# A change to a kernel

A Trainium2 kernel in raw Bass. Each change is traced through the code before it is run; then its result is given, and at the end why.

## The inputs

From the reference program:

~~~python
D_MODEL = 1024
BATCH = 1
SEQ = 256
DEPTH = 2
GRID_W = 64
CTX_LEN = 256
D_MIX = D_MODEL
HEAD_DIM = 64
CONV_CH = D_MIX // 4
CONV_K = 3
ATT_HEADS = D_MIX // 2 // HEAD_DIM
ATT_KV_HEADS = 2
ATT_GROUP = ATT_HEADS // ATT_KV_HEADS
WINDOW = 128
BLOCK = 128
GLA_HEADS = D_MIX // 4 // HEAD_DIM
GLA_DK = HEAD_DIM
GLA_DV = HEAD_DIM
GLA_RANK = 16
GLA_NORMALIZER = 16.0
GLA_CHUNK = 32
D_FF = ((8 * D_MODEL + 3 * 256 - 1) // (3 * 256)) * 256
N_MOD = 6
ROPE_BASE = 10000.0
EPS = 1e-6
COL_SIZES = (CONV_CH, CONV_CH, CONV_CH,
             ATT_HEADS * HEAD_DIM, ATT_KV_HEADS * HEAD_DIM, ATT_KV_HEADS * HEAD_DIM,
             GLA_HEADS * GLA_DK, GLA_HEADS * GLA_DK, GLA_HEADS * GLA_DV, GLA_HEADS * GLA_DV,
             2 * GLA_RANK)
N_IN = sum(COL_SIZES)
COL_SPLITS = tuple(int(v) for v in np.cumsum(COL_SIZES)[:-1])
N_MEM = 256
MLSTM_HEADS = 4
MLSTM_HEAD_DIM = D_MODEL // 16
MLSTM_WIDTH = MLSTM_HEADS * MLSTM_HEAD_DIM
MLSTM_CHUNK = 64
MLSTM_CONV = 4
def setup_inputs(seed=0):
    out = dict(first_inputs(seed))
    for name, value in second_inputs(seed + 1).items():
        if name != "x":
            out[name + "_2"] = value
    return out
def setup_inputs(seed=0):
    import zlib
    import numpy as np
    out = dict(_drawn_inputs(seed))
    spreads = {}
    factors = {'attn_sink': 3.886,
     'gla_norm_g': 3.989,
     'mlstm_b_i_2': 51.435,
     'conf_ln_b_2': 3.094,
     'norm_xattn_w_2': 3.54,
     'norm_final_w_2': 8.481,
     'mlstm_norm_w_2': 3.621}
    for name, (base, spread) in spreads.items():
        noise = np.random.default_rng([zlib.crc32(name.encode()), seed]).standard_normal(out[name].shape)
        drawn = base * np.exp(spread * noise) if base else spread * noise
        out[name] = __import__('jax').numpy.asarray(drawn.astype(out[name].dtype))
    for name, factor in factors.items():
        out[name] = (out[name] * factor).astype(out[name].dtype)
    return out
~~~

## The kernel

This version passes the check below. Parts that the changes do not touch are left out, as marked.

~~~python
from contextlib import ExitStack
import numpy as np
import concourse.bass as bass
from concourse import mybir
F32 = mybir.dt.float32
F32R = mybir.dt.float32r
U8 = mybir.dt.uint8
ALU = mybir.AluOpType
ACT = mybir.ActivationFunctionType
AX = mybir.AxisListType
P = 128
D = 1024
KT = D // P
T = 256
# ... lines 15 to 33 left out
    at, n = {}, 0
    for layer in range(DEPTH):
# ... lines 36 to 38 left out
    for layer in range(DEPTH):
# ... lines 40 to 43 left out
        at[name, 0] = (n, n + width)
# ... lines 45 to 57 left out
CONV_AT = 7
TAPS = 31
FIRST_SPLITS = (IN_SPLITS, 2 * IN_SPLITS + 4 + 2 * FFN_PIECES)
def stream_kinds():
    return (["mod"] * EARLY + ["split"] * FIRST_SPLITS[0] + ["mod"] * WINDOWS[0]
            + ["split"] * (FIRST_SPLITS[1] - FIRST_SPLITS[0]) + ["mod"] * WINDOWS[1]
            + ["split"] * (4 + FFN_PIECES + CONV_AT) + ["conv"] + ["split"] * (13 - CONV_AT + 12 + FFN_PIECES + CONV_AT) + ["conv"])
def split_place(s):
    kinds = stream_kinds()
    at = [n for n, kind in enumerate(kinds) if kind == "split"]
    return at[s] if s < len(at) else s - len(at) + len(kinds)
def build(nc, A, y_out):
    with ExitStack() as ctx:
# ... lines 71 to 110 left out
        def v(name, layer=0, lo=0, hi=None):
# ... lines 112 to 118 left out
        def await_next(e, name, n=1):
            k = seen[e.engine, name] = seen.get((e.engine, name), 0) + n
            e.wait_ge(sem(name), k)
# ... lines 122 to 137 left out
        splits, wanted = {}, {}
# ... lines 139 to 150 left out
        def split_ahead(e, who, more=1, it=0, upto=None):
            wanted[who] = wanted.get(who, AHEAD) + more
            end = wanted[who] if upto is None else min(wanted[who], upto)
            for s in range(splits.get(who, 0), end):
                n = split_place(s)
                raw, hi, lo = ring[:, n % SLOTS, :], ring_hi[:, s % SPLITS, :], ring_lo[:, n % SLOTS, :]
                if who == "act":
                    e.wait_ge(sem(f"piece_in_{n % SLOTS}"), 16 * (n // SLOTS + 1) + it * (16 * LOOP // SLOTS))
                    if s >= SPLITS:
                        e.wait_ge(sem("piece_used"), split_place(s - SPLITS) + 1 + it * LOOP)
                    e.activation(hi, raw, ACT.Copy).then_inc(sem("piece_rounded"), 1)
                else:
                    e.wait_ge(sem("piece_rounded"), s + 1 + it * LOOP)
                    e.tensor_tensor(lo, raw, hi.bitcast(F32), ALU.subtract).then_inc(sem("piece_split"), 1)
            splits[who] = end
# ... lines 166 to 172 left out
            return ins
        def whose(g, who):
            if isinstance(who, list):
                return who[g]
            return who or ("act" if g % 2 == 0 else "dve")
        def pe_products(pe, groups, ready, who=None, late=None, at=range(4), inside=lambda k: None, before=lambda g: None):
            counts = {"act": base(pe, "product_out_act"), "dve": base(pe, "product_out_dve")}
            ends, weights = [], []
            front = min(4, len(groups))
            def term(g, k):
                terms, rows_, n, _, _ = groups[g]
                stationary, moving = terms[k]
                hi, lo = weights[g]
                for i, (w, a) in enumerate(((hi, 0), (hi, 1), (lo, 0))):
                    last = k == len(terms) - 1 and i == 2
                    mm(pe, bank[at[g % 4]][:, 0:n], stationary(w, a), moving(w, a), start=k == 0 and i == 0, stop=last,
                       last_of=f"product_in_{whose(g, who)}" if last else None)
                if k == len(terms) - 1 and (g + 1 == len(groups) or groups[g + 1][4] == "new"):
                    stream["release"] = True
            for g, group in enumerate(groups):
                w = whose(g, who)
                counts[w] += 1
                ends.append((w, counts[w]))
                if g >= 4:
                    pe.wait_ge(sem(f"product_out_{ends[g - 4][0]}"), ends[g - 4][1])
                    before(g)
                weights.append(piece_slot(pe) if group[4] == "new" else weights[-1])
                if g < front - 1:
                    continue
                for k in range(len(group[0])):
                    if g == front - 1:
                        inside(k)
# ... lines 205 to 212 stand in the diff
        def take_products(e, me, groups, who=None, between=lambda g: None, upto=None, at=range(4)):
            for g, (_, rows_, n, evs, held) in enumerate(groups):
                if held == "new":
                    split_ahead(e, me, upto=upto)
                if whose(g, who) != me:
                    advance(e, f"product_out_{whose(g, who)}", 1)
                    between(g)
                    continue
                await_next(e, f"product_in_{me}")
                for ev in evs:
                    if ev[0] == "copy":
                        _, out, scale, a, b = ev
                        src = bank[at[g % 4]][0:rows_, a:b]
                        if me == "act":
                            ins = e.activation(out, src, ACT.Copy, scale=scale)
                        elif scale == 1.0:
                            ins = e.tensor_copy(out, src)
                        else:
                            ins = e.tensor_scalar(out, src, scale, None, ALU.mult)
                    elif ev[0] == "rows":
                        _, out, a, b = ev
                        ins = e.tensor_copy(out, bank[at[g % 4]][a:b, 0:n])
                    elif ev[0] == "function":
                        ins = e.activation(ev[1], bank[at[g % 4]][:, 0:n], ev[2])
                    elif ev[0] == "gated":
                        _, out, gate, count = ev
                        e.wait_ge(sem("product_out_act"), count)
                        ins = e.tensor_tensor(out, bank[at[g % 4]][:, 0:n], gate, ALU.mult)
                    else:
                        _, x, gain, a, b = ev
                        ins = e.scalar_tensor_tensor(x, bank[at[g % 4]][0:rows_, a:b], gain, x, ALU.mult, ALU.add)
                ins.then_inc(sem(f"product_out_{me}"), 1)
                between(g)
# ... lines 246 to 251 left out
        def feature_major(outs, a, b, scale=1.0, rows_=P):
            res = []
            for c, out in enumerate(outs):
                terms = [((lambda w, _, k=k, c=c: w[:, k * 256 + c * P:k * 256 + (c + 1) * P]),
                          (lambda _, p, k=k: h(p, k, a, b))) for k in range(KT)]
                res.append((terms, rows_, b - a, copy(out, b - a, scale), "new" if c == 0 else "same"))
            return res
# ... lines 259 to 272 left out
        def pe_mean(pe, b, tiles, n0, n1, last_of="mean_square"):
            sq = base(pe, "squared")
            for k in tiles:
                if k == tiles[0]:
                    await_next(pe, "squares_summed")
                else:
                    pe.wait_ge(sem("squared"), sq + k + 1)
                mm(pe, bank[b][:, n0:n1], const("mean"), hT[:, k, n0:n1], start=k == tiles[0], stop=k == tiles[-1],
                   last_of=last_of if k == tiles[-1] else None)
            advance(pe, "squared", KT)
# ... lines 283 to 312 left out
        def act_rms(act, b, n0, n1):
            await_next(act, "mean_square")
            rs = mixT[:, 0, n0:n1]
            link(act, act.activation(rs, bank[b][:, n0:n1], ACT.Ln, bias=EPS))
            act.activation(rs, rs, ACT.Exp, scale=-0.5).then_inc(sem("inverse_rms"), 1)
# ... lines 318 to 342 left out
        def dve_apply(dve, segments):
            for k in range(KT):
                dve_norm_tile(dve, segments, k)
                if k:
                    dve_rest_tile(dve, segments, k - 1, "h_split")
            dve_rest_tile(dve, segments, KT - 1, "h_split")
# ... lines 349 to 353 left out
        def dve_later_half(dve, segment, first):
            def step(g):
                if first <= g < first + KT:
                    dve_norm_tile(dve, [segment], g - first)
                if first < g <= first + KT:
                    dve_rest_tile(dve, [segment], g - first - 1, "late_split")
# ... lines 360 to 399 left out
        def pe_ffn(pe, run, off=0, ready="h_split", between=lambda f: None):
# ... lines 401 to 434 left out
        def act_ffn(act, run, off, gains=None, between=lambda f: None):
            act.preload_act_table_set("silu_and_others")
            for f in range(FT + 1):
                if f < FT:
                    split_ahead(act, "act")
# ... lines 440 to 449 left out
            for j in range(FT // 2):
                split_ahead(act, "act")
# ... lines 452 to 456 left out
        def dve_ffn(dve, run, off, gains, upto=4, n1=None, between=lambda f: None):
            n1 = off + T if n1 is None else n1
            for f in range(FT + 1):
                if f < FT:
                    split_ahead(dve, "dve")
# ... lines 462 to 469 left out
            for j in range(FT // 2):
                split_ahead(dve, "dve")
# ... lines 472 to 650 left out
        def b1_groups(layer):
            n = 2 * T if layer == 0 else T
            zt = lambda i, b=n: Zt[:, i, 0:b]
            g = []
            for j, tiles in enumerate(((0, 1), (2, 3), (4, 5))):
                g += feature_major([zt(i) for i in tiles], 0, n)
            for tiles in ((6, 7), (8, 9)):
                g += feature_major([zt(i) for i in tiles], 0, n, HD ** -0.5)
            for terms, rows_, width, _, held in feature_major([None], 0, 2 * T):
                g.append((terms, rows_, width, [("rows", lrT(d), 32 * d, 32 * d + 16) for d in range(2)], held))
            g += feature_major([zt(10, 2 * T), zt(18, 2 * T)], 0, 2 * T)
            g += feature_major([zt(11), zt(12)], 0, n, HD ** -0.5)
            g += feature_major([zt(13, 2 * T), zt(14, 2 * T)], 0, 2 * T)
            for out, (terms, rows_, width, _, held) in zip((zt(15), zt(16)), feature_major([None, None], 0, n)):
                g.append((terms, rows_, width, [("function", out, ACT.Silu)], held))
            g += token_major([tok[:, t * 384 + P:(t + 1) * 384] for t in range(4)])
            return g
        B1_WHO = ([("act", "dve")[g % 2] for g in range(10)] + ["dve"] + [("act", "dve")[g % 2] for g in range(6)]
# ... lines 669 to 1078 left out
        def act_gla_out(act, layer):
            split_ahead(act, "act", 0)
# ... lines 1081 to 1089 left out
        def dve_gla_out(dve, layer):
# ... lines 1091 to 1100 left out
            split_ahead(dve, "dve", -1)
# ... lines 1102 to 1105 left out
            split_ahead(dve, "dve", 1)
# ... lines 1107 to 1174 left out
        def z2(i):
            return Zt[:, i, 0:T]
        def b2_groups(layer):
            g = feature_major([z2(8), z2(9)], 0, T)
            g += feature_major([z2(6), z2(7)], 0, T)
            for c in range(2):
                terms, rows_, n, _, held = g[c]
                g[c] = (terms, rows_, n, [("function", z2(8 + c), ACT.Sigmoid)], held)
                terms, rows_, n, _, held = g[2 + c]
                g[2 + c] = (terms, rows_, n, [("gated", CP[:, c, 30:30 + T], z2(8 + c), act_outs[layer] + c + 1)], held)
            g += feature_major([UP[:, 0, 3:259], UP[:, 1, 3:259]], 0, T)
            g += feature_major([UP[:, 2, 3:259], UP[:, 3, 3:259]], 0, T)
            g += token_major([SG[:, t, :] for t in range(2)], n=16)
            g += token_major([tok[:, t * 768:t * 768 + 256] for t in range(2)])
            for out, (terms, rows_, n, _, held) in zip((z2(4), z2(5)), feature_major([None, None], 0, T)):
                g.append((terms, rows_, n, [("function", out, ACT.Sigmoid)], held))
            for j in range(2):
                g += feature_major([z2(10 + 2 * j), z2(11 + 2 * j)], 0, T, HD ** -0.5)
            for j in range(2):
                g += feature_major([z2(14 + 2 * j), z2(15 + 2 * j)], 0, T)
# ... lines 1195 to 1201 left out
        def pe_mixer(pe, layer):
            def step(g):
# ... lines 1204 to 1219 left out
                if g == MEANS:
                    await_next(pe, "conv_out", 2)
                    for c in range(2):
                        mm(pe, bank[6][:, 0:T], const("mean"), z2(6 + c), start=c == 0, stop=c == 1,
                           last_of="ln_mean" if c == 1 else None)
                if g == VARS:
                    for c in range(2):
                        await_next(pe, "ln_squared")
                        mm(pe, bank[7][:, 0:T], const("mean"), z2(8 + c), start=c == 0, stop=c == 1,
                           last_of="ln_var" if c == 1 else None)
            return step
        def act_mixer(act, layer):
            def step(g):
# ... lines 1233 to 1236 left out
                if g == CONV:
                    for c in range(2):
                        await_next(act, "conv_sums")
                        act.activation(z2(6 + c), bank[5][:, c * T:(c + 1) * T], ACT.Identity,
                                       bias=v("c_conv_b", layer, c, c + 1)).then_inc(sem("conv_out"), 1)
                if g == MEANS + 1:
                    for c in range(2):
                        await_next(act, "ln_centred")
                        act.activation(z2(8 + c), z2(6 + c), ACT.Square).then_inc(sem("ln_squared"), 1)
# ... lines 1246 to 1249 left out
                if g == UNITS:
                    for c in range(4):
                        await_next(act, "m_conv")
                        act.activation(z2(c), z2(c), ACT.Silu)
                    for c in range(2):
                        await_next(act, "ln_scaled")
                        act.activation(mixT[:, 2 + c, 0:T], z2(6 + c), ACT.Silu, bias=v("ln_b", layer, c, c + 1))\
# ... lines 1257 to 1260 left out
        def dve_mixer(dve, layer):
            z, t = SG[:, :, 4:16], sc[:, 0:24].rearrange("p (t c) -> p t c", t=2)
            def step(g):
# ... lines 1264 to 1274 left out
                if 6 <= g < 10:
# ... lines 1276 to 1278 left out
                    link(dve, dve.tensor_scalar(z2(c), UP[:, c, 0:T], w[0], v("m_conv_b", layer, c, c + 1),
                                                ALU.mult, ALU.add))
                    for j in range(1, 4):
                        ins = dve.scalar_tensor_tensor(z2(c), UP[:, c, j:j + T], w[j], z2(c), ALU.mult, ALU.add)
# ... lines 1283 to 1300 left out
                if g == MEANS + 1:
# ... lines 1302 to 1305 left out
                    for c in range(2):
                        dve.scalar_tensor_tensor(z2(6 + c), bank[6][:, 0:T], -4.0, z2(6 + c), ALU.mult, ALU.add)\
# ... lines 1308 to 1311 left out
                if g == VARS + 2:
                    await_next(dve, "ln_centred", 2)
                    await_next(dve, "ln_rms")
                    for c in range(2):
                        dve.scalar_tensor_tensor(z2(6 + c), z2(6 + c), v("ln_w", layer, c, c + 1), rms2(0),
# ... lines 1317 to 1368 left out
                if i in (2, 3):
                    dve_split_mix(dve, (i,), T)
                c = (i - 7) // 2
                if i % 2 == 1 and 0 <= c < 4:
                    dve_split_mix(dve, (4 + c,), T)
            return step
        def act_m_square(act, layer, c):
            act.wait_ge(sem("heads_out"), heads_before[layer] + 10 + 2 * c)
            act.activation(z2(8 + c), z2(6 + c), ACT.Square).then_inc(sem("m_squared"), 1)
        def pe_m_means(pe):
            for c in range(2):
                await_next(pe, "m_squared")
                mm(pe, bank[2 + c][:, 0:T], const("head_mean"), z2(8 + c), start=True, stop=True, last_of="m_mean_square")
        def act_m_norm(act, layer):
            act_m_square(act, layer, 1)
            act.preload_act_table_set("natural_log")
            await_next(act, "m_mean_square", 2)
            both = Zt[:, 12:14, T:2 * T]
            link(act, act.activation(both, psum[:, 2:4, 0:T], ACT.Ln, bias=EPS))
            act.activation(both, both, ACT.Exp, scale=-0.5).then_inc(sem("m_rms"), 1)
            for c in range(2):
                await_next(act, "m_normed")
                act_split_mix(act, (c,), T)
        def dve_m_norm(dve, layer):
            await_next(dve, "m_rms")
            for c in range(2):
                link(dve, dve.scalar_tensor_tensor(z2(6 + c), z2(6 + c), v("m_norm", layer, c, c + 1), rms2(c),
                                                   ALU.mult, ALU.mult))
                dve.tensor_tensor(mixT[:, c, 0:T], z2(6 + c), z2(4 + c), ALU.mult).then_inc(sem("m_normed"), 1)
            await_next(dve, "m_normed", 2)
            dve_split_mix(dve, (0, 1), T)
# ... lines 1400 to 1411 stand in the diff
                         v=[[tok[:, t * 768 + h * P:t * 768 + (h + 1) * P] for t in range(2)]] * 2,
                         place=[(slice(0, P), slice(q * P, (q + 1) * P)) for q in range(TT)],
                         out=mixT[:, h, 0:T]) for h in range(4)]
        LG = sc[:, 0:16].rearrange("p (t e) -> p t e", t=2)
        RK = sc[:, 16:32].rearrange("p (t e) -> p t e", t=2)
        EX = sc[:, 32:48].rearrange("p (t e) -> p t e", t=2)
        TOP = sc[:, 48:50].rearrange("p (t e) -> p t e", t=2)
        CMP = mixT[:, 0, 0:128].rearrange("p (t i j) -> p t i j", t=2, i=N_EXP)
        EQ = mixT[:, 1, 0:16].rearrange("p (t e) -> p t e", t=2)
        POS = sc[:, 52:72].rearrange("p (t e) -> p t e", t=2)
        GT = sc[:, 72:92].rearrange("p (t e) -> p t e", t=2)
        g_tok = [mix_lo[:, at:at + 2, :].rearrange("p a b -> p (a b)") for at in (4, 6, 0, 2)]
        y_e = Z[:, 7680:8704]
        silu_b = [Z[:, 8704 + i * 256:8960 + i * 256] for i in range(2)]
        hid_tok = [Z[:, 9216 + i * 256:9472 + i * 256] for i in range(2)]
        place_w = [Z[:, 9728 + i * 256:9984 + i * 256] for i in range(2)]
        select_w = Z[:, 10240:10496].rearrange("p (t n) -> p t n", t=2)
        select = Zr[:, 10496:11008].rearrange("p (t u n) -> p t u n", t=2, u=2)
        g_part = [a_hi[:, 4 * i:4 * i + 4, :].rearrange("p a b -> p (a b)") for i in range(2)]
        g_sums = [psum[:, 6:8, :].rearrange("p a b -> p (a b)"), psum[:, 0:2, :].rearrange("p a b -> p (a b)")]
        def hid_e(f, part):
            return Zr[:, (2 * f + part) * P:(2 * f + part + 1) * P]
        def router_groups():
            return token_major([LG[:, t, :] for t in range(2)], n=N_EXP)
        def dve_router(dve):
            for t in range(2):
                ins = dve.tensor_tensor(CMP[:, t], LG[:, t].unsqueeze(1).to_broadcast([P, N_EXP, N_EXP]),
                                        LG[:, t].unsqueeze(2).to_broadcast([P, N_EXP, N_EXP]), ALU.is_gt)
            dve.tensor_reduce(TOP[:, :, 0], LG[:, :, :], AX.X, ALU.max)
            link(dve, dve.tensor_copy(EX[:, :, :], LG[:, :, :]))
            link(dve, dve.tensor_reduce(RK[:, :, :], CMP[:, :, :, :], AX.X, ALU.add))
            for j in range(N_EXP - 1):
# ... lines 1444 to 1598 left out
        def act_expert(act, pre, r, i, it, pair):
            for j in range(PAIRS + 1):
                if j < PAIRS:
                    split_ahead(act, "act", 2, it=it)
# ... lines 1603 to 1608 left out
                else:
                    split_ahead(act, "act", it=it)
# ... lines 1611 to 1615 left out
            for j in range(PAIRS):
                if j:
                    split_ahead(act, "act", it=it)
# ... lines 1619 to 1624 left out
        def dve_expert(dve, pre, r, i, it, pair, following):
            for j in range(PAIRS + 1):
                if j < PAIRS:
                    split_ahead(dve, "dve", 2, it=it)
# ... lines 1629 to 1635 left out
                else:
                    split_ahead(dve, "dve", it=it)
# ... lines 1638 to 1644 left out
            for j in range(PAIRS):
                if j:
                    split_ahead(dve, "dve", it=it)
# ... lines 1648 to 1666 left out
        def act_experts(act, pre, first):
            n0, w0 = splits["act"], wanted["act"]
# ... lines 1669 to 1678 left out
            splits["act"], wanted["act"] = n0, w0
        def dve_experts(dve, pre, first):
            n0, w0 = splits["dve"], wanted["dve"]
# ... lines 1682 to 1692 left out
            splits["dve"], wanted["dve"] = n0, w0
# ... lines 1694 to 1754 left out
        def dve_split_mem(dve, layer, tiles):
            for k in tiles:
                await_next(dve, "mem_rounded")
                dve.scalar_tensor_tensor(h_lo[:, k, T:2 * T], xT[:, k, T:2 * T], v("norm_mem", layer, k, k + 1),
                                         a_hi[:, k, T:2 * T].bitcast(F32), ALU.mult, ALU.subtract)\
                   .then_inc(sem("late_split"), 1)
# ... lines 1761 to 1777 left out
                if n >= SLOTS:
                    sp.wait_ge(sem("piece_used"), n - SLOTS + 1)
                load(n, n % SLOTS)
                if n == EARLY:
                    sp.dma_start(cst[:, N_FIRST:N_CONST], A["constants"][:, N_FIRST:N_CONST]).then_inc(sem("rest_in"), 16)
                    sp.dma_start(Z[:, 0:LEVELS * P], A["level_masks"]).then_inc(sem("rest_in"), 16)
                    sp.dma_start(gate_w[:, :, :], A["gate_w"]).then_inc(sem("rest_in"), 16)
            rounds = n_pieces // SLOTS
            with sp.Fori(2, rounds, 1) as r:
                for s in range(SLOTS):
                    sp.wait_ge(sem("piece_used"), (r - 1) * SLOTS + s + 1)
                    load(r * SLOTS + s, s)
            for s in range(n_pieces % SLOTS):
                sp.wait_ge(sem("piece_used"), (rounds - 1) * SLOTS + s + 1)
                load(rounds * SLOTS + s, s)
            sp.wait_ge(sem("phase_dve"), EXPERT_PHASES)
            with sp.If(sp.value_load(overflow[0:1, 0:1], min_val=0, max_val=1) > 0):
                again = N_EXP * FFN_PIECES
                with sp.Fori(0, again // SLOTS, 1) as r:
                    for s in range(SLOTS):
                        sp.wait_ge(sem("piece_used"), n_pieces + r * SLOTS + s - SLOTS + 1)
                        load(r * SLOTS + (n_pieces + s - again), (n_pieces + s) % SLOTS)
                sp.wait_ge(sem("y_ready"), 4)
            sp.nop()
            for half in range(2):
                sp.wait_ge(sem("y_ready"), half + 1)
                tiles = slice(4 * half, 4 * half + 4)
                sp.dma_start(y_out[:, tiles, :], hT[:, tiles, 0:T]).then_inc(sem("y_stored"), 16)
            sp.wait_ge(sem("y_stored"), 32)
        @block.tensor
        def _(pe):
            for layer in range(DEPTH):
# ... lines 1810 to 1816 stand in the diff
                phase_end(pe)
                pe_gla_levels(pe, layer)
                pe_gla_out(pe, layer)
                pe_products(pe, out_groups(range(KT), n, gate_gain(layer, 0), 2), "mix_split", "dve", at=OUT_BANKS,
                            inside=lambda k: pe_head_means(pe, layer) if k == 1 else None)
                pe_mean(pe, 5, (5, 6, 7), 0, n)
                pe_ffn(pe, 2 * layer, between=(lambda f: pe_mem_mean(pe, f)) if layer else lambda f: None)
                if layer == 0:
                    pe_ffn(pe, 1, T, "late_split")
                    pe_mean(pe, 0, (7,), 0, T, None)
                    pe_mean(pe, 0, (3, 4, 5, 6, 7), T, 2 * T)
                else:
                    pe_mean(pe, 4, (3, 4, 5, 6, 7), 0, 2 * T, "two_means")
            for layer in range(DEPTH):
                pe_products(pe, b2_groups(layer), "h_split", B2_WHO, before=pe_mixer(pe, layer))
                phase_end(pe)
                heads_before[layer] = base(pe, "heads_out")
                pe_attention(pe, fox_pairs() + mlstm_pairs())
                pe.wait_ge(sem("neg_max"), base(pe, "neg_max"))
# ... lines 1836 to 1843 stand in the diff
                pe_products(pe, out_groups(range(4), T, one, 4), "mix_split", "dve")
                pe_mean(pe, 4, (5, 6, 7), 0, T)
                if layer == 0:
                    pe_ffn(pe, 3)
                    pe_mean(pe, 4, (3, 4, 5, 6, 7), 0, T)
                else:
                    pe_products(pe, router_groups(), "h_split")
                    phase_end(pe)
                    pe_router(pe)
                    pe_experts(pe, "e", 0)
                    pe_last_norm(pe, "e")
                    phase_end(pe)
                    with pe.If(pe.value_load(overflow[0:1, 0:1], min_val=0, max_val=1) > 0):
                        pe_experts(pe, "o", N_EXP // 2)
                        pe_last_norm(pe, "o")
                    pe.nop()
        @block.scalar
        def _(act):
            for layer in range(DEPTH):
                n = 2 * T if layer == 0 else T
                if layer == 0:
                    act_first(act)
                act_rms(act, 0, 0, 2 * T)
                if layer == 0:
                    act_apply(act, [b1_segment(0, 0, 0), b1_segment(0, 0, 1)])
                else:
                    act_apply(act, [b1_segment(1, 0, 0)])
                in_outs[layer] = base(act, "product_in_act")
                later = act_later_half(act, b1_segment(1, 0, 1), 0) if layer else lambda g: None
                steps = act_in_steps(act, layer)
                take_products(act, "act", b1_groups(layer), B1_WHO, lambda g: (later(g), steps(g)), FIRST_SPLITS[layer])
                phase_end(act)
                act_attention(act, b1_pairs(layer), act_mod_heads(act, layer))
                phase_end(act)
                act_gla_levels(act, layer)
                act_gla_out(act, layer)
                act_gla_norm(act, layer)
                square = act_square_residual(n)
                take_products(act, "act", out_groups(range(KT), n, gate_gain(layer, 0), 2), "dve", lambda g: square(act, g),
                              at=OUT_BANKS)
                act_rms(act, 5, 0, n)
                act_apply(act, [b1_segment(layer, 1, 0)])
                if layer == 0:
                    act_ffn(act, 0, 0, between=act_later_half(act, b1_segment(0, 1, 1), 3))
                    act_ffn(act, 1, T)
                else:
                    act_ffn(act, 2, 0, lambda k: v("final1", 0, k, k + 1), lambda f: act_mem_root(act, f))
            for layer in range(DEPTH):
                if layer == 0:
                    act_two_norms(act)
                    act_apply(act, [two_segment])
                else:
                    act_rms(act, 4, 0, T)
                    act_apply(act, [b2_segment("norm_mix", 1)])
                act_outs[layer] = base(act, "product_in_act")
                take_products(act, "act", b2_groups(layer), B2_WHO, act_mixer(act, layer))
                phase_end(act)
                act_attention(act, fox_pairs() + mlstm_pairs(), act_mix_step(act, layer))
                act_m_norm(act, layer)
# ... lines 1903 to 1911 stand in the diff
                act_split_mix(act, range(4), T)
                square = act_square_residual(T)
                take_products(act, "act", out_groups(range(4), T, one, 4), "dve", lambda g: square(act, g))
                act_rms(act, 4, 0, T)
                act_apply(act, [b2_segment("norm_ffn", layer)])
                if layer == 0:
                    act_ffn(act, 3, 0)
                else:
                    take_products(act, "act", router_groups())
                    phase_end(act)
                    act_router(act)
                    act_experts(act, "e", 0)
                    act_last_norm(act, "e")
                    phase_end(act)
                    with act.If(act.value_load(overflow[0:1, 0:1], min_val=0, max_val=1) > 0):
                        act_experts(act, "o", N_EXP // 2)
                        act_last_norm(act, "o")
                    act.nop()
        @block.vector
        def _(dve):
            for layer in range(DEPTH):
                n = 2 * T if layer == 0 else T
                if layer == 0:
                    dve_first(dve)
                await_next(dve, "inverse_rms")
                if layer == 0:
                    dve_apply(dve, [b1_segment(0, 0, 0), b1_segment(0, 0, 1)])
                else:
                    dve_apply(dve, [b1_segment(1, 0, 0)])
                if layer == 0:
                    dve.wait_ge(sem("rest_in"), 48)
# ... lines 1943 to 1945 left out
                steps = dve_in_steps(dve, layer)
                take_products(dve, "dve", b1_groups(layer), B1_WHO, lambda g: (later(g), steps(g)), FIRST_SPLITS[layer])
                phase_end(dve)
                dve_attention(dve, b1_pairs(layer))
                phase_end(dve)
                dve_gla_levels(dve, layer)
                dve_gla_out(dve, layer)
                dve_gla_norm(dve, layer)
                total = dve_sum_residual(n)
                take_products(dve, "dve", out_groups(range(KT), n, gate_gain(layer, 0), 2), "dve", lambda g: total(dve, g),
                              at=OUT_BANKS)
                await_next(dve, "inverse_rms")
                dve_apply(dve, [b1_segment(layer, 1, 0)])
                if layer == 0:
                    dve_ffn(dve, 0, 0, lambda q: gate_gain(0, 1)(q, 0), KT,
                            between=dve_later_half(dve, b1_segment(0, 1, 1), 3))
                    dve_ffn(dve, 1, T, lambda q: gate_gain(0, 1)(q, 1))
                else:
                    dve_ffn(dve, 2, 0, lambda q: gate_gain(1, 1)(q, 0), n1=2 * T, between=lambda f: dve_mem_norm(dve, f))
            for layer in range(DEPTH):
                if layer == 0:
                    dve_two_norms(dve)
                    await_next(dve, "inverse_rms")
                    dve_apply(dve, [two_segment])
                    dve_first_normed(dve)
                else:
                    await_next(dve, "inverse_rms")
                    dve_apply(dve, [b2_segment("norm_mix", 1)])
                take_products(dve, "dve", b2_groups(layer), B2_WHO, dve_mixer(dve, layer))
                phase_end(dve)
                dve_attention(dve, fox_pairs() + mlstm_pairs(), dve_mix_step(dve, layer))
                dve_m_norm(dve, layer)
# ... lines 1978 to 1986 stand in the diff
                dve_split_mix(dve, range(4), T)
                total = dve_sum_residual(T)
                take_products(dve, "dve", out_groups(range(4), T, one, 4), "dve", lambda g: total(dve, g))
                await_next(dve, "inverse_rms")
                dve_apply(dve, [b2_segment("norm_ffn", layer)])
                if layer == 0:
                    dve_ffn(dve, 3, 0, lambda q: 1.0)
                else:
                    take_products(dve, "dve", router_groups())
                    phase_end(dve)
                    dve_router(dve)
                    dve_experts(dve, "e", 0)
                    dve_last_norm(dve, "e")
                    phase_end(dve)
                    with dve.If(dve.value_load(overflow[0:1, 0:1], min_val=0, max_val=1) > 0):
                        link(dve, dve.tensor_scalar(POS[:, :, :], POS[:, :, :], -float(P), None, ALU.add))
                        dve.memset(place_w[1], 0.0)
                        dve_experts(dve, "o", N_EXP // 2)
                        dve_last_norm(dve, "o")
                    dve.nop()
        @block.gpsimd
        def _(pool):
            for layer in range(DEPTH):
                pool_sinks(pool, b1_pairs(layer), layer * B1_PHASES // DEPTH + 1)
            pool.dma_start(xT[:, :, T:2 * T], A["memT"]).then_inc(sem("mem_in"), 16)
            for layer in range(DEPTH):
                pool.wait_ge(sem("product_out_dve"), gated_outs[layer])
                for shift in range(4):
                    for q in range(4):
                        pool.dma_start(CPS[32 * shift:32 * shift + 32, :, q, :],
                                       CP[32 * q:32 * q + 32, :, shift:shift + 284]).then_inc(sem("shifted"), 16)
EXPERT_PHASES = 12
# ... lines 2019 to 2039 left out
    after = np.where(r[None, :] >= r[:, None], 0.0, NEG)
# ... lines 2041 to 2057 left out
def by_columns(w, width=256):
    k, n = w.shape
    return w.reshape(k // P, P, n // width, width).transpose(2, 1, 0, 3).reshape(-1, P, PIECE)
# ... lines 2061 to 2069 left out
def conv_piece(w):
    out = np.zeros((4, 32, 2, 4, 8, 32), np.float32)
    for tap in range(TAPS):
        for ch in range(32):
            out[tap % 4, ch, :, :, tap // 4, ch] = w[tap].reshape(2, 4, 32)[:, :, ch]
    return out.reshape(1, P, PIECE)
def columns(x, tile=P):
    x = np.asarray(x)
    return x.reshape(-1, P).T
def rows(x):
    x = np.asarray(x).reshape(1, -1)
    return np.broadcast_to(x, (P, x.shape[1]))
def kernel(**inputs):
    import concourse.bacc as bacc
    from concourse.bass_utils import run_bass_kernel_spmd
    i = {k: np.asarray(a) for k, a in inputs.items()}
    pieces = []
    mods = np.concatenate([by_columns(i["w_mod"][l]) for l in range(DEPTH)], 0)
    heads = np.array([64 * h + k for t in range(4) for h in (t, t + 4) for k in range(64)])
    for l in range(DEPTH):
        w = i["w_in"][l]
        none = np.zeros((D, 224), np.float32)
        w = np.concatenate([w[:, 0:768], w[:, 768:1280][:, heads], w[:, 2560:2576], none[:, 0:16], w[:, 2576:2592], none[:, 16:], w[:, 1280:2048], w[:, 2304:2560],
                            w[:, 2048:2304]], 1)
        out = i["w_out"][l]
        out = np.concatenate([out[0:256], out[256:768][heads], out[768:]], 0)
        if l == 0:
            pieces += [mods[0:EARLY], by_columns(w), mods[EARLY:EARLY + MOD_PIECES], by_columns(out)]
        else:
            pieces += [by_columns(w), mods[EARLY + MOD_PIECES:], by_columns(out)]
        for _ in range(2 if l == 0 else 1):
            pieces += ffn_pieces(i["w_up"][l][:, 0:FF], i["w_up"][l][:, FF:2 * FF], i["w_down"][l])
    for l in range(DEPTH):
        w = i["w_in_2"][l]
# ... lines 2104 to 2111 stand in the diff
            pieces.append(by_columns(np.concatenate([i["router_w_2"][0], np.zeros((D, 248), np.float32)], 1)))
            for e in range(N_EXP):
                pieces += expert_pieces(i["moe_w_gate_2"][0, e], i["moe_w_up_2"][0, e], i["moe_w_down_2"][0, e])
    pieces.append(pieces[-2 * N_EXP][0:AHEAD])
    vec = np.zeros((P, N_VEC), np.float32)
    def put(name, layer, cols):
        a, b = VEC[name, layer]
        vec[:, a:b] = cols
    for l in range(DEPTH):
        put("b_mod", l, columns(i["b_mod"][l]))
        put("norm1", l, columns(i["norm1_g"][l]))
        put("norm2", l, columns(i["norm2_g"][l]))
        put("conv_w", l, columns(i["conv_w"][l]))
        put("sink", l, rows(i["attn_sink"][l]))
        put("gla_g", l, columns(np.concatenate([i["gla_norm_g"][l], i["gla_norm_g"][l]])))
        put("norm_mix", l, columns(i["norm_mix_w_2"][l]))
        put("m_conv_w", l, columns(i["mlstm_conv_w_2"][l]))
        put("m_conv_b", l, columns(i["mlstm_conv_b_2"][l]))
        put("gate_b", l, rows(np.concatenate([i["mlstm_b_i_2"][l], i["mlstm_b_f_2"][l], i["fox_b_f_2"][l]])))
        put("m_norm", l, columns(i["mlstm_norm_w_2"][l]))
        put("c_conv_b", l, columns(i["conf_conv_b_2"][l]))
        put("ln_w", l, columns(i["conf_ln_w_2"][l]))
        put("ln_b", l, columns(i["conf_ln_b_2"][l]))
        put("norm_x", l, columns(i["norm_xattn_w_2"][l]))
        put("norm_mem", l, columns(i["norm_mem_w_2"][l]))
        put("norm_ffn", l, columns(i["norm_ffn_w_2"][l]))
    put("final1", 0, columns(i["final_norm_g"]))
    put("final2", 0, columns(i["norm_final_w_2"]))
    c_both = np.stack([columns(i["c"][0]), columns(i["c_ctx"])], 2).reshape(P, 16)
    gate_w = np.zeros((64, DEPTH, 256), np.float32)
    for d in range(2):
        gate_w[32 * d:32 * d + 16] = i["gla_gate_w"][:, d].transpose(1, 0, 2)
# ... lines 2144 to 2147 left out
    arrays = dict(
        stream=np.concatenate(pieces, 0), xT=turned(i["x"][0]), ctxT=turned(i["ctx"][0]), memT=turned(i["mem_2"][0]),
# ... lines 2150 to 2159 left out
~~~

## The check

Each version is built for the chip and then run in the instruction-level simulator with its race detector on. The run must end, and the outputs must be finite and agree with the reference within bounds. A version can fail by a data race, a semaphore race, a deadlock, NaN or inf, wrong values, a read of memory that it has not written, or a refusal by the build. The simulator fills memory that was never written with NaN and refuses most reads of bytes that still belong to an earlier tile. The race detector takes semaphore waits and drains, with what follows from them, as order. Queue order serves between TensorE's matmuls and transposes, except in the row-tile case below; on another engine it does not order a compute instruction's write after an earlier compute instruction's read, whatever the distance. It also counts as data races, when nothing orders them, two engines on one PSUM bank and 32-partition quadrant, reads included; two matmuls from different row tiles of one tiling mode into one bank and quadrant; and two Pool instructions in which different Q7 cores both read or both write the same 16 partitions, the cores being counted from each operand's start partition. A wait on an engine's compute instruction covers its earlier compute instructions. Most reads of SBUF or PSUM bytes last written under another tensor's name are refused, padding included.

## Change 1, to the kernel above

~~~diff
--- before.py
+++ after.py
@@ -205,8 +205,8 @@
                         await_next(pe, ready)
                         for first in range(g):
                             term(first, k)
-                    if late and g == late:
-                        await_next(pe, "late_split")
+                    if late and g == late[0]:
+                        await_next(pe, late[1])
                     term(g, k)
             for w, k in counts.items():
                 seen[pe.engine, f"product_out_{w}"] = k
@@ -1400,12 +1400,13 @@
         def x_groups(layer):
             g = []
             for j in range(2):
-                g += feature_major([z2(2 * j), z2(2 * j + 1)], 0, T, float(P) ** -0.5)
-            for j in range(2):
                 g += feature_major([z2(4 + 2 * j), z2(5 + 2 * j)], T, 2 * T)
             for j in range(2):
                 g += token_major([tok[:, t * 768 + 256 * j:t * 768 + 256 * (j + 1)] for t in range(2)], 2)
+            for j in range(2):
+                g += feature_major([z2(2 * j), z2(2 * j + 1)], 0, T, float(P) ** -0.5)
             return g
+        X_BANKS, X_QUERIES, X_MEAN = (2, 3, 4, 5), 8, 0
         def x_pairs():
             return [dict(apart=None, nk=T, mask=const("masks", 128, 384), init=[3 * NEG] * 2, sinks=None,
                          scores=[[(Zt[:, h, q * P:(q + 1) * P], z2(4 + h), T)] for q in range(TT)],
@@ -1810,7 +1811,7 @@
                 n = 2 * T if layer == 0 else T
                 if layer == 0:
                     pe_first(pe)
-                pe_products(pe, b1_groups(layer), "h_split", B1_WHO, late=10 if layer else None,
+                pe_products(pe, b1_groups(layer), "h_split", B1_WHO, late=(10, "late_split") if layer else None,
                             before=pe_in_steps(pe, layer))
                 phase_end(pe)
                 pe_attention(pe, b1_pairs(layer), pe_mod_heads(pe, layer))
@@ -1836,8 +1837,8 @@
                 pe.wait_ge(sem("scores_read"), base(pe, "scores_read"))
                 pe_products(pe, out_groups(MIXER_TILES, T, one, 2), "mix_split", "dve", at=MIXER_BANKS,
                             inside=lambda k: pe_m_means(pe) if k == 2 else None)
-                pe_mean(pe, 4, (5, 6, 7), 0, T)
-                pe_products(pe, x_groups(layer), "h_split", late=4)
+                pe_products(pe, x_groups(layer), "late_split", late=(X_QUERIES, "h_split"), at=X_BANKS,
+                            inside=lambda k: pe_mean(pe, X_MEAN, (5, 6, 7), 0, T) if k == 2 else None)
                 phase_end(pe)
                 pe_attention(pe, x_pairs())
                 phase_end(pe)
@@ -1903,9 +1904,11 @@
                 square = act_square_residual(T)
                 take_products(act, "act", out_groups(MIXER_TILES, T, one, 2), "dve", lambda g: square(act, g),
                               at=MIXER_BANKS)
-                act_rms(act, 4, 0, T)
+                split_ahead(act, "act", 1)
+                act_rms(act, X_MEAN, 0, T)
                 act_apply(act, [b2_segment("norm_x", layer)])
-                take_products(act, "act", x_groups(layer))
+                split_ahead(act, "act", -1)
+                take_products(act, "act", x_groups(layer), at=X_BANKS)
                 phase_end(act)
                 act_attention(act, x_pairs())
                 phase_end(act)
@@ -1978,9 +1981,11 @@
                 total = dve_sum_residual(T)
                 take_products(dve, "dve", out_groups(MIXER_TILES, T, one, 2), "dve", lambda g: total(dve, g),
                               at=MIXER_BANKS)
+                split_ahead(dve, "dve", 1)
                 await_next(dve, "inverse_rms")
                 dve_apply(dve, [b2_segment("norm_x", layer)])
-                take_products(dve, "dve", x_groups(layer))
+                split_ahead(dve, "dve", -1)
+                take_products(dve, "dve", x_groups(layer), at=X_BANKS)
                 phase_end(dve)
                 dve_attention(dve, x_pairs())
                 phase_end(dve)
@@ -2104,8 +2109,8 @@
         w = np.concatenate([w[:, 1288:1544], w[:, 1032:1288], w[:, 0:512], w[:, 1024:1032], w[:, 3080:3088],
                             np.zeros((D, 240), np.float32), w[:, 512:1024], w[:, 1544:3080]], 1)
         w = by_columns(w)
-        pieces += [w[0:CONV_AT], conv_piece(i["conf_conv_w_2"][l]), w[CONV_AT:], by_columns(i["w_out_2"][l]), by_columns(i["xattn_w_q_2"][l]),
-                   by_columns(i["xattn_w_kv_2"][l]), by_columns(i["xattn_w_o_2"][l], 512)]
+        pieces += [w[0:CONV_AT], conv_piece(i["conf_conv_w_2"][l]), w[CONV_AT:], by_columns(i["w_out_2"][l]), by_columns(i["xattn_w_kv_2"][l]),
+                   by_columns(i["xattn_w_q_2"][l]), by_columns(i["xattn_w_o_2"][l], 512)]
         if l == 0:
             pieces += ffn_pieces(i["ffn_w_gate_2"][0], i["ffn_w_up_2"][0], i["ffn_w_down_2"][0])
         else:
~~~

### Trace

1. The hunks, in order.
 - `pe_products`: `late` becomes a pair (group index, semaphore name).
 - `x_groups`: the 4 key and 4 value groups now precede the 4 query groups. `X_BANKS` is (2,3,4,5), `X_QUERIES` is 8 and `X_MEAN` is 0.
 - The layer call passes `(10, "late_split")`.
 - PE second part: the standalone `pe_mean(pe, 4, ...)` goes. x products start on `late_split`, use banks 2 to 5, and run the mean in bank 0 from `inside` at k == 2.
 - ACT: `split_ahead(act, "act", 1)` before `act_rms(act, X_MEAN, 0, T)`, `split_ahead(act, "act", -1)` after the apply, and `at=X_BANKS`.
 - DVE: the same +1 and -1 around `inverse_rms` and `dve_apply`.
 - Host: `xattn_w_kv_2` pieces now precede `xattn_w_q_2`.

2. Group order and late index. Each `feature_major` call yields 2 groups, so keys are groups 0 to 3. The two `token_major` calls take 2 token tiles each, giving groups 4 to 7. Queries are 8 to 11, which matches `X_QUERIES` = 8. The host puts kv pieces first and q pieces second. Every group awaits `product_in` on its owner, with `whose` alternating by g. The order agrees on all sides.

3. Waits in `pe_products`. `await_next(pe, ready)` runs once per k at g == 3, so 8 waits on `late_split`; at g == 8 there are 8 waits on `h_split`. Previously the same 8 and 8 were taken, swapped. Where `dve_split_mem` is called is left out. The totals balance.

4. The mean inside the front. Could PE hang? At k == 2 PE waits `squares_summed` and `squared`, which follow the residual evacuation in the mixer's `take_products`. Those depend on mixer products already issued. Afterwards PE waits for no `h_split` until group 8, and group 4 waits on evacuation that ACT does after its apply. No cycle appears in these waits.

5. Banks. x products now begin without the old mean's wait for mixer evacuation. Does bank 2 to 5 overlap `MIXER_BANKS`? `pe_m_means` writes banks 2 and 3 during those products, so 2 and 3 are not live product banks there; ACT's read of `psum[:, 2:4, 0:T]` precedes `m_rms`, then `m_normed`, then the mix tiles PE awaits. Whether 4 and 5 are in `MIXER_BANKS` is on a line left out. Bank 0 is rewritten only after the residual is done. Nothing printed shows a conflict.

6. The prefetch bookkeeping. The lines are `wanted[who] = wanted.get(who, AHEAD) + more`, `end = wanted[who] if upto is None else min(wanted[who], upto)`, `for s in range(splits.get(who, 0), end)` and, unconditionally, `splits[who] = end`. The mixer's `take_products` passes no `upto`, so on leaving it `splits` equals `wanted`; call this W.
 - +1: `wanted` = W+1, the loop runs s = W, and `splits` = W+1.
 - -1: `wanted` = W, `range(W+1, W)` is empty, and `splits` falls back to W.
 - x group 0 ("new"): `wanted` = W+1, `range(W, W+1)` runs s = W again.
 - x group 2: s = W+1, the ordinary next one.
 So is piece W split twice on each engine? By these lines, yes, on both ACT and DVE.

7. Does the passing code use -1 the same way? In `dve_gla_out` the -1 comes after `b1_groups`, whose `take_products` had `FIRST_SPLITS[layer]` as `upto`. There `wanted` is AHEAD beyond the cap while `splits` stopped at the cap, so -1 moves `splits` up to `wanted` - 1, and +1 does the last one. `splits` does not move back there. The new sites have no cap, so the rollback is new.

8. Consequence on ACT. The first pass over W waits `piece_in`, writes `hi = ring_hi[:, W % SPLITS, :]` and increments `piece_rounded` to W+1 (it = 0). The second pass, at x group 0, repeats the activation on the same `raw` and `hi` and raises `piece_rounded` to W+2. Both of its waits are for values already reached, so nothing holds it back.

9. Consequence on DVE. The first pass waits `piece_rounded` >= W+1, reads `hi`, writes `lo`, and raises `piece_split`. The second pass, at its x group 0, waits `piece_rounded` >= W+1 again. ACT's first increment already satisfies this, so the wait does not cover ACT's second write of `hi`.
 Is there another edge? `split_ahead` comes first in the loop body, before `advance(e, "product_out_act", 1)` for group 0. Before it DVE finished `dve_apply`; that can follow ACT's rounding of the norm tiles, all of which precede ACT's second split in ACT's program. No printed wait orders DVE's second read of `hi` after ACT's second write, nor the reverse: a read and a write of one SBUF slot from two engines with no edge between them.

10. PE side of the same slot. `piece_slot` is left out, but a wait for a split count of W+1 would be met by DVE's first pass. PE's group 4 waits for group 0 on `product_out_act`, which orders ACT's second `hi` write but not DVE's second `lo` write. A matmul reading `lo` of W may thus meet a DVE write as well. The Trainium skill's overview page treats unsynchronised concurrent access to one memory by independent engines as a real hazard, which is this case.

11. After that. At x group 2, s = W+1, DVE waits `piece_rounded` >= W+2, a count ACT's duplicate has already produced. DVE may therefore read `hi` of W+1 while ACT is writing it. The counter stays one too high for every later piece, and layer 1 adds one more. `piece_split` is likewise ahead by one, so later consumers are released one piece early.
 Could this be harmless because rewritten bytes are equal? `ring_lo` is indexed by the same n % SLOTS as `ring`, which suggests a shared slot, though the allocation is left out; with shared bytes the second pass would also corrupt values. The shifted counter breaks the hi/lo handoff in either case.

12. Weighing. The reorder, late waits and host order hold; the bank list cannot be settled from the printed lines. The rollback of `splits` follows entirely from printed code and happens on both engines in layer 0. Its earliest effect is unordered access to `ring_hi` between ACT and DVE, with wrong values only a later effect. The forecast is a data race.

Verdict before the run: it fails with a data race (chance of passing: 5 in 100).

### Result

The version read memory that it had not written, or went out of bounds.

~~~text
RuntimeError: Attempt to read data for sbuf tensor ring_58 (id: 15) accessed memory that's potentially conflicting with
  - ring_lo_59 (line 78, 
~~~

## Trying a fix

Step 6 found it; step 11 suspected the bytes shared by `ring` and `ring_lo`. The message, cut after `line 78, `, has ACT's second read of `ring_58` meeting `ring_lo_59` bytes. A repair must keep `splits` from falling while `wanted` does; `split_ahead` serves both engines.

~~~diff
--- before.py
+++ after.py
@@ -163,5 +163,5 @@
                     e.wait_ge(sem("piece_rounded"), s + 1 + it * LOOP)
                     e.tensor_tensor(lo, raw, hi.bitcast(F32), ALU.subtract).then_inc(sem("piece_split"), 1)
-            splits[who] = end
+            splits[who] = max(splits.get(who, 0), end)
         def mm(pe, *args, last_of=None, **kw):
             ins = pe.matmul(*args, **kw)
~~~

After +1, `splits` stays at W+1; -1 lowers only `wanted`, and x group 0 raises it to W+1 with an empty range. Each piece is split once, and the lead returns to its old size. `dve_gla_out` is unaffected, since there `end` lies above `splits`. The risk left is what the first fault hid: `MIXER_BANKS` against `X_BANKS` and bank 0, and the earlier x products, which rest partly on unprinted lines. Chance of passing: 77 in 100.

The patched version passed the check.

The run confirms that the patched version passes; it was not run on a chip. The patch cures the fault: each engine splits a piece once, with no added wait, and the reorder, early mean and +1 stay. The clamp sits in the shared helper, so both engines' sites are mended. The cause writes "ACT's second read of `ring_58`", but the message, as far as it is printed, names no engine; ACT is an inference from the code.

## Why change 1 failed

The check's own rule decides the case: most reads of SBUF or PSUM bytes last written under another tensor's name are refused. The allocation is left out; that `ring` and `ring_lo` share bytes is read from the message. Before the change, in the printed lines from the mixer products to the x products, `take_products` alone called `split_ahead`, with `more` at 1 for each new piece, so `wanted` and `splits` rose together and no piece was read again after its split. A chip would be harmed too: by the code ACT's repeat could round the low part as if it were the weight, and both split counters would run ahead.

The trace in hindsight. The cause was reached in steps 6 and 7; the forecast went wrong in steps 11 and 12. Step 11 saw that `ring_lo[:, n % SLOTS, :]` uses the same index as `raw`, then treated sharing only as a route to wrong values. The printed arguments pointed further: `lo` takes the slot index of `raw`, whereas `hi` takes `s % SPLITS`. If the names share bytes, the stated rule refuses the repeated read itself. Step 12 ranked a race as the earliest effect without comparing it with that refusal.

The races in steps 9 and 10 rest on the same duplicate, so the patched version lacks them; no run shows them.

Step 3's eight waits per semaphore and step 7's contrast with the cap hold. Step 5 could not settle banks 4 and 5 from the printed lines; the patched version keeps `X_BANKS` unchanged and passes.

To carry over. When a helper that advances a progress counter is called with a negative step, check whether it also moves the record of work already done backwards. If the repeated work converts a buffer in place under a second name, check the ownership rule on its first repeated read before ranking races.
